# A change to a kernel

A Trainium2 kernel in raw Bass. Each change is traced through the code before it is run; then its result is given, and at the end why.

## The inputs

From the reference program:

~~~python
D_MODEL = 1024
BATCH = 1
SEQ = 512
DEPTH = 1
DEC_BATCH = 8
DEC_SEQ = 4
PAST_LEN = 4096
PAGE_SIZE = 128
RWKV_HEADS = 8
RWKV_HEAD_DIM = 64
RWKV_WIDTH = RWKV_HEADS * RWKV_HEAD_DIM
LORA_W = 64
LORA_A = 64
LORA_V = 32
LORA_G = 128
RWKV_SPLITS = (RWKV_WIDTH, 2 * RWKV_WIDTH, 3 * RWKV_WIDTH, 3 * RWKV_WIDTH + LORA_W, 3 * RWKV_WIDTH + LORA_W + LORA_A)
RWKV_COLS = 3 * RWKV_WIDTH + LORA_W + LORA_A + LORA_G
GN_EPS = RWKV_HEAD_DIM * 1e-5
CONV_WIDTH = 31
CONV_CH = 512
CONV_BUF = CONV_WIDTH - 1
N_MEM = 256
MEM_HEADS = 4
MEM_HEAD_DIM = 128
MEM_WIDTH = MEM_HEADS * MEM_HEAD_DIM
N_BRANCH = 3
OFF_GLU = RWKV_COLS
OFF_Q = OFF_GLU + 2 * CONV_CH
OFF_GATE = OFF_Q + MEM_WIDTH
IN_COLS = OFF_GATE + N_BRANCH * D_MODEL
N_EXPERTS = 128
TOP_K = 8
D_EXPERT = 256
D_SHARED = 256
ROUTED_SCALE = 2.5
MOE_BLOCK = 64
LN_EPS = 1e-5
ALPHA = (2 * DEPTH) ** 0.25
BETA = (8 * DEPTH) ** -0.25
kernel_name = 'rwkv7_conformer_memattn_moe_deepnorm_step'
~~~

The reference program's inputs, by name, type and shape:

~~~text
x_prompt: float32 [1, 512, 1024]
x_sample: float32 [8, 4, 1024]
state_wkv: float32 [1, 8, 8, 64, 64]
state_shift: float32 [1, 8, 1024]
state_conv: float32 [1, 8, 30, 512]
cache_mem_k: float32 [1, 8, 256, 4, 128]
cache_mem_v: float32 [1, 8, 256, 4, 128]
mem_prompt: float32 [1, 256, 1024]
w_in: float32 [1, 1024, 6400]
w_in_vmix: float32 [0, 1024, 32]
mu_shift: float32 [1, 1792]
mu_vmix: float32 [0, 32]
w0: float32 [1, 512]
w_up: float32 [1, 64, 512]
a0: float32 [1, 512]
a_up: float32 [1, 64, 512]
v0: float32 [0, 512]
v_up: float32 [0, 32, 512]
g_up: float32 [1, 128, 512]
k_k: float32 [1, 512]
k_a: float32 [1, 512]
r_k: float32 [1, 8, 64]
lnx_g: float32 [1, 512]
lnx_b: float32 [1, 512]
w_o_a: float32 [1, 512, 1024]
conv_w: float32 [1, 31, 512]
conv_b: float32 [1, 512]
cn_g: float32 [1, 512]
cn_b: float32 [1, 512]
w_o_b: float32 [1, 512, 1024]
w_mem_kv: float32 [1, 1024, 1024]
w_o_c: float32 [1, 512, 1024]
w_out: float32 [1, 1024, 1024]
ln1_g: float32 [1, 1024]
ln1_b: float32 [1, 1024]
ln2_g: float32 [1, 1024]
ln2_b: float32 [1, 1024]
w_router: float32 [1, 1024, 128]
b_router: float32 [1, 128]
w_e1: float32 [1, 128, 1024, 256]
w_e3: float32 [1, 128, 1024, 256]
w_e2: float32 [1, 128, 256, 1024]
w_s1: float32 [1, 1024, 256]
w_s3: float32 [1, 1024, 256]
w_s2: float32 [1, 256, 1024]
~~~

## The kernel

This version passes the check below. Parts that the changes do not touch are left out, as marked.

~~~python
from contextlib import ExitStack
import concourse.bass as bass
from concourse import mybir
F32 = mybir.dt.float32
U32 = mybir.dt.uint32
I32 = mybir.dt.int32
ALU = mybir.AluOpType
ACT = mybir.ActivationFunctionType
AX = mybir.AxisListType
ds = bass.ds
P = 128
D = 1024
KD = D // P
SEQ, BS, TS = 512, 8, 4
# ... lines 15 to 20 left out
HD = 64
CH = 64
# ... lines 23 to 32 left out
NE, TOPK, DE = 128, 8, 256
# ... lines 34 to 41 left out
NTT = len(TILES)
# ... lines 43 to 65 left out
OUT_WKV = OUT_LOAD + 1
OUT_ALL = OUT_WKV + NTT
FRONT_ONLY = ("column_tile_done", "column_banks_free", "column_tile_copied", "half_tile_done", "half_tile_copied",
              "half_tile_shifted", "glu_done", "glu_tail_turned", "glu_tail_copied", "lora_product", "lora_copied",
              "outgate_product", "outgate_copied", "norms_spread", "keys_normed", "bonus_sums", "bonus_done",
              "lora_weights", "mem_loaded", "conv_rows_written", "mem_weights_used", "mem_rows_copied",
              "memory_written", "key_cache_turned", "sample_att", "sample_rows_copied", "restart_ready",
              "sample_scores", "mem_turned", "memT_ready", "kT_turned", "kT_ready", "key_cacheT_ready",
              "key_sums_read", "sample_att_copied", "sprob_ready", "sprob_turned", "sprobT_ready", "probsT_ready",
              "scores_done", "probs_ready", "probs_turned", "att_copied", "att_done", "rate_inputs", "key_squares",
              "key_sums", "outgate_inputs", "key_norms", "bonus_terms", "sample_att_turned", "sample_decay",
              "sample_maxima", "sprob_raw", "maxima", "scores_read", "key_roots", "rates_cumulated",
              "rates_before", "att_zeroed")
LATE = ("experts_picked", "queue_places", "z_product", "z_mean", "z_squares", "z_variance", "z_deviation", "h_rows_ready",
        "h_turned", "h_turned_copied", "router_done", "router_copied", "shared_hidden", "shared_silu", "shared_act",
        "one_hot_ready", "slots_found", "slot_indices_ready", "rows_gathered_0", "rows_gathered_1", "rows_scattered_0",
        "rows_scattered_1", "pair_rows_turned", "pair_rows_copied", "pair_products", "pair_silu", "pair_hidden",
        "hidden_turned", "hidden_copied", "pair_output", "output_scaled_vector", "output_scaled_scalar", "rounds_known",
# ... lines 84 to 90 stand in the diff
    def __init__(self, nc, ctx):
        self.nc, self.ctx, self.sems = nc, ctx, {}
        self.arena = self.sb("arena", [P, ARENA])
        self.ident = self.sb("ident", [P, P])
        self.fold = self.sb("fold", [P, HD])
        self.upper = self.sb("upper", [P, 2, P])
        self.lower = self.sb("lower", [P, P])
        self.ones = self.sb("ones", [P, P])
        self.heads = self.sb("heads", [P, P])
        self.vec = self.sb("vec", [P, N_VEC])
        self.taps = self.sb("taps", [P, TAPS * KW])
        self.slot = self.sb("slot", [P, 2 * SLOTS])
        self.half = self.sb("half", [P, 1])
        self.row = self.sb("row", [P, NTT])
        self.valid = self.sb("valid", [P, 1])
        self.eps = self.sb("eps", [P, 2])
        self.rounds = self.sb("rounds", [P, 1], I32)
        self.index = self.sb("index", [P, 4, 2], U32)
# ... lines 109 to 111 left out
    def sem(self, name):
        name = REUSED.get(name, name)
        if name not in self.sems:
            self.sems[name] = self.nc.alloc_semaphore(name=name)
        return self.sems[name]
# ... lines 117 to 131 left out
def stage_load(nc, m, io):
# ... lines 133 to 145 left out
    for i, (c0, n) in enumerate(TILES):
# ... lines 147 to 156 left out
    with nc.Block() as block:
# ... lines 158 to 183 left out
        def _(pool):
            pool.memset(m.ident[:], 1.0)
            pool.drain()
            pool.affine_select(out=m.ident[:], in_=m.ident[:], compare_op=ALU.is_equal, fill=0.0, base=0,
# ... lines 188 to 195 left out
            pool.memset(m.eps[:, 0:1], GN_EPS)
            pool.memset(m.eps[:, 1:2], LN_EPS)
# ... lines 198 to 222 left out
            for j in range(KW):
                for h in range(2):
                    cols = spread[:, h * HD:(h + 1) * HD]
                    pool.affine_select(out=cols, in_=cols, compare_op=ALU.not_equal, fill=1.0, base=-32 * j - 16 * h,
# ... lines 227 to 234 left out
        def _(pe):
            pe.wait_ge(m.sem("identity_ready"), 1)
            for g, (sem, val, n, sources, _) in enumerate(groups):
# ... lines 238 to 240 left out
                for k, src in enumerate(sources):
                    last = pe.transpose(m.ps[g % 8][:, k * n:(k + 1) * n] if src.shape[1] == P else None,
                                        src, m.ident[0:n, 0:n])
                last.then_inc(s_t, 1)
        @block.vector
        def _(dve):
            for g, (_, _, n, sources, out) in enumerate(groups):
# ... lines 248 to 266 left out
O_SY = O_SV[1] - TS * HD // 2
O_SSTATE = O_WBUF + 1024
O_STMP = O_TOP + 2 * WEXP
# ... lines 270 to 320 left out
def front_programs(m, io):
# ... lines 322 to 342 left out
    up, down, before = m.at(O_UP, KW, SEQ), m.at(O_DOWN, KW, SEQ), cum
# ... lines 344 to 351 left out
    SCALE = float(P) ** -0.5
    sem = m.sem
# ... lines 354 to 362 left out
    def sync(sp):
# ... lines 364 to 405 left out
              .then_inc(sem("conv_rows_written"), 16)
# ... lines 407 to 409 left out
        for q in range(N_STEP):
            r = q // 2
            if q == 1:
                sp.wait_ge(sem("mem_rows_copied"), 4)
                for t in range(MT):
                    for x, name in enumerate(("out_mk", "out_mv")):
# ... lines 416 to 421 left out
            if b is not None:
# ... lines 423 to 425 left out
            if b is not None:
# ... lines 427 to 432 left out
    def gpsimd(pool):
# ... lines 434 to 441 left out
        for h in range(2):
            r = slice(h * HD, (h + 1) * HD)
# ... lines 444 to 449 left out
    def tensor(pe):
# ... lines 451 to 460 left out
        for j in range(KW):
            pe.transpose(m.ps[4][0:BUF, j * P:(j + 1) * P], ext[:, j, SEQ:SEQ + BUF], m.ident[:, :])
        for j in range(KW):
            last = pe.transpose(m.ps[5][0:BS * TS, j * P:(j + 1) * P], new_glu[:, j, :], m.ident[:, :])
# ... lines 465 to 467 left out
        for g in range(4):
            for k in range(4):
                c = 4 * (g % 2) + k
                mm = pe.transpose(m.ps[g][:, k * P:(k + 1) * P], memrow[:, g // 2, c * P:(c + 1) * P], m.ident[:, :])
# ... lines 472 to 491 left out
        def turn_keys():
            pe.wait_ge(sem("mem_rows_copied"), 4)
            for h in range(MH):
                for t in range(MT):
                    mm = pe.transpose(m.ps[2 + h // 2][:, (h % 2) * NM + t * P:(h % 2) * NM + (t + 1) * P],
                                      kvrow[:, t, h * P:(h + 1) * P], m.ident[:, :])
            mm.then_inc(sem("kT_turned"), 1)
        def turn_cache(b):
# ... lines 500 to 512 left out
            for h in range(MH):
                for t in range(MT):
                    mm = pe.transpose(m.ps[2 + h // 2][:, (h % 2) * NM + t * P:(h % 2) * NM + (t + 1) * P],
                                      kcache[b % 2][:, t, h * P:(h + 1) * P], m.ident[:, :])
# ... lines 517 to 526 left out
        def turn_sample(b):
            pe.wait_ge(sem("sprob_ready"), b + 1)
            for t in range(MT):
                mm = pe.transpose(sample_half(b)[:, t * P:(t + 1) * P], sprob[:, b % 2, t * P:(t + 1) * P], m.ident[:, :])
# ... lines 531 to 551 left out
        def turn_probs(h):
            pe.wait_ge(sem("probs_ready"), h + 1)
            for t in range(MT):
                for i in range(4):
                    mm = pe.transpose(m.ps[4 + t][:, i * P:(i + 1) * P], probs[:, i, t * P:(t + 1) * P], m.ident[:, :])
# ... lines 557 to 565 left out
        def attend(q):
# ... lines 567 to 569 left out
            if b is not None:
                turn_cache(b)
            b = piece(q, 2, 3, BS)
            if b is not None:
                sample_scores(b)
            b = piece(q, 3, 3, BS)
            if b is not None:
                turn_sample(b)
            b = piece(q, 4, 3, BS)
            if b is not None:
                sample_values(b)
            h = piece(q, 3, 6, MH)
            if h is not None:
                scores(h)
            h = piece(q, 5, 6, MH)
            if h is not None:
                turn_probs(h)
            h = piece(q, 6, 6, MH)
            if h is not None:
                mix_values(h)
        def prepare(q):
            for g, (at, bank) in enumerate(LORA_AT):
                if at == q:
                    j, r = g // 2, slice(64 * (g % 2), 64 * (g % 2) + 64)
# ... lines 594 to 604 left out
                    for h, (a, b) in enumerate(halves):
# ... lines 606 to 608 left out
            if q == KEY_SUMS_AT:
                pe.wait_ge(sem("key_squares"), 1)
                pe.wait_ge(sem("key_cacheT_ready"), 10)
                for h, (a, b) in enumerate(halves):
# ... lines 613 to 616 left out
            for j, (at, bank) in enumerate(OUTGATE_AT):
                if at == q:
                    if j == 0:
                        pe.wait_ge(sem("outgate_inputs"), 1)
# ... lines 621 to 625 left out
                    for h, (a, b) in enumerate(halves):
# ... lines 627 to 629 left out
            for j, (at, bank) in enumerate(SPREAD_AT):
                if at == q:
# ... lines 632 to 640 left out
                    for h, (a, b) in enumerate(halves):
# ... lines 642 to 644 left out
            for j, (at, bank) in enumerate(BONUS_AT):
                if at == q:
# ... lines 647 to 651 left out
                    for h, (a, b) in enumerate(halves):
# ... lines 653 to 660 left out
        for b in range(BS):
            mm = pe.transpose(m.ps[6 + b // 4][:, (b % 4) * P:(b % 4 + 1) * P], srows[:, b, :], m.ident[:, :])
# ... lines 663 to 667 left out
        for q, src in enumerate((rec, None, key, val, kkey, bkey)):
            if q in (2, 4):
                pe.wait_ge(s_bc, 2 + q // 2)
            for j in range(KW):
                mm = pe.transpose(m.ps[q][0:NS, j * P:(j + 1) * P],
                                  decay_s[:, j, :] if src is None else src[:, j, SEQ:NT], m.ident[:, :])
            mm.then_inc(sem("sample_rows"), 1)
    def scalar(act):
# ... lines 676 to 685 left out
        copy_tiles(0, T_GLU, KW, ACT.Copy)
        copy_tiles(KW, T_GLU + KW, KW, ACT.Sigmoid)
        copy_tiles(N_GLU, T_Q, N_Q, ACT.Copy)
        act.wait_ge(s_gt, 1)
        act.activation(last_rows[0:BUF, 0, :], m.ps[4][0:BUF, :], ACT.Copy)
        act.activation(last_rows[0:BS * TS, 1, :], m.ps[5][0:BS * TS, :], ACT.Copy).then_inc(s_gc, 1)
        for g in range(4):
            act.wait_ge(sem("mem_turned"), g + 1)
            act.activation(memT[:, 4 * (g % 2):4 * (g % 2) + 4, (g // 2) * P:(g // 2 + 1) * P],
                           m.ps[g][:, :].rearrange("p (k n) -> p k n", k=4), ACT.Copy).then_inc(sem("memT_ready"), 1)
        for half in range(2):
            act.wait_ge(sem("mem_weights_used"), 2 * half + 2)
            for t in range(MT):
                act.activation(kvrow[:, t, half * W:(half + 1) * W], m.ps[4 + 2 * half + t][:, :], ACT.Copy)\
                   .then_inc(sem("mem_rows_copied"), 1)
        def copy_half(q):
# ... lines 702 to 706 left out
            act.activation(tmp[r % 2][:, 1 + a:1 + b], m.ps[h][:, 0:HALF], ACT.Copy)
            act.activation(proj[:, t, 1 + a:1 + b], m.ps[h][:, 0:HALF], ACT.Copy, scale=one_mu[:, t - T_RW:t - T_RW + 1])\
               .then_inc(s_hev, 1)
        def attend(q):
            if q == 0:
                act.wait_ge(sem("kT_turned"), 1)
                for g in range(2):
                    act.activation(kT[:, 2 * g:2 * g + 2, :], m.ps[2 + g][:, :].rearrange("p (k n) -> p k n", k=2), ACT.Copy)\
                       .then_inc(sem("kT_ready"), 1)
            b = piece(q, 1, 3, BS)
            if b is not None:
                act.wait_ge(sem("key_cache_turned"), b + 1)
                for g in range(2):
                    act.activation(kcT[b % 2][:, 2 * g:2 * g + 2, :], m.ps[2 + g][:, :].rearrange("p (k n) -> p k n", k=2),
                                   ACT.Copy).then_inc(sem("key_cacheT_ready"), 1)
            b = piece(q, 2, 3, BS)
            if b is not None:
                act.wait_ge(sem("sample_maxima"), b + 1)
                act.activation(sprob[:, b % 2, :], sample_half(b), ACT.Exp, bias=sstat[:, 0, b:b + 1], scale=SCALE,
                               accum_out=sstat[:, 2, b:b + 1]).then_inc(sem("sprob_raw"), 1)
            b = piece(q, 3, 3, BS)
            if b is not None:
                act.wait_ge(sem("sprob_turned"), b + 1)
                act.activation(sprobT[:, b % 2].rearrange("p t n -> p (t n)"), sample_half(b), ACT.Copy)\
                   .then_inc(sem("sprobT_ready"), 1)
            b = piece(q, 4, 3, BS)
            if b is not None:
                act.wait_ge(sem("sample_att"), b + 1)
                act.activation(srows[:, b, :], sample_half(b)[:, 0:P], ACT.Copy).then_inc(sem("sample_att_copied"), 1)
            h = piece(q, 3, 6, MH)
            if h is not None:
                act.wait_ge(sem("maxima"), h + 1)
                for i in range(4):
                    last = act.activation(probs[:, i, :], m.ps[4 + i // 2][:, (i % 2) * NM:(i % 2 + 1) * NM], ACT.Exp,
                                          bias=stats[:, i:i + 1], scale=SCALE, accum_out=stats[:, 8 + i:9 + i])
                last.then_inc(sem("scores_read"), 1)
            h = piece(q, 5, 6, MH)
            if h is not None:
                act.wait_ge(sem("probs_turned"), h + 1)
                for t in range(MT):
                    act.activation(probsT[:, t, :], m.ps[4 + t][:, :], ACT.Copy).then_inc(sem("probsT_ready"), 1)
            h = piece(q, 6, 6, MH)
            if h is not None:
                act.wait_ge(sem("att_done"), h + 1)
                if h == 0:
                    act.wait_ge(sem("conv_rows_written"), 16 * (1 + BS))
                act.activation(att[:, h, 0:SEQ], m.ps[6][:, :], ACT.Copy).then_inc(sem("att_copied"), 1)
        def prepare(q):
# ... lines 755 to 758 left out
                act.activation(proj[:, T_G, 1:PW], proj[:, T_G, 1:PW], ACT.Sigmoid).then_inc(sem("outgate_inputs"), 1)
            for g, (at, bank) in enumerate(LORA_AT):
                if at == q:
                    j, out, vec = g // 2, (rate, agate)[g % 2], (V_W0, V_A0)[g % 2]
                    act.wait_ge(s_lora, g + 1)
                    for h, (a, b) in enumerate(halves):
                        last = act.activation(out[:, j, a:b], m.ps[bank + h][:, 0:HALF], ACT.Sigmoid,
                                              bias=m.vec[:, vec + j:vec + j + 1])
                    last.then_inc(s_lc, 1)
            for j, (at, bank) in enumerate(OUTGATE_AT):
                if at == q:
                    act.wait_ge(s_g, j + 1)
                    for h, (a, b) in enumerate(halves):
                        last = act.activation(outg[:, j, a:b], m.ps[bank + h][:, 0:HALF], ACT.Copy)
                    last.then_inc(s_gcop, 1)
            if q == KEY_SUMS_AT + 2:
                act.wait_ge(sem("key_sums_read"), 1)
                act.activation(norm, norm, ACT.Sqrt).then_inc(sem("key_roots"), 1)
            if q == N_STEP - 3:
                act.wait_ge(sem("sample_scores"), BS)
                act.wait_ge(sem("att_copied"), MH)
                for h in range(MH):
                    act.activation(q_in[:, h, 0:SEQ], att[:, h, 0:SEQ], ACT.Copy)
# ... lines 782 to 798 left out
        for g in range(2):
            act.wait_ge(sem("sample_att_turned"), g + 1)
            at = SEQ + 4 * SB * g
            for h in range(MH):
                act.activation(sample_cols(q_in[:, h, at:at + 4 * SB]),
                               m.ps[6 + g][:, :].rearrange("p (b c) -> p b c", b=4)[:, :, (h + 1) * WIN - TS:(h + 1) * WIN],
                               ACT.Copy)
        for q in range(6):
            act.wait_ge(sem("sample_rows"), q + 1)
            act.activation(rows[0:NS, q, :], m.ps[q][0:NS, :], ACT.Copy).then_inc(sem("sample_rows_copied"), 1)
    def vector(dve):
# ... lines 810 to 831 left out
        for j in range(KW):
            cols = sample_cols(conv[:, j, SEQ:NT])
            dve.tensor_scalar(cols, cols, m.vec[:, V_CB + j:V_CB + j + 1], None, ALU.add)
# ... lines 835 to 850 left out
        def maxima(q):
            h = piece(q, 3, 6, MH)
            if h is not None:
# ... lines 854 to 862 left out
            if b is not None:
# ... lines 864 to 869 left out
        def normalise(q):
            h = piece(q, 3, 6, MH)
            if h is not None:
# ... lines 873 to 879 left out
            if b is not None:
# ... lines 881 to 885 left out
        def spread_product(j, bank):
            dve.wait_ge(s_back, j + 1)
            for h, (a, b) in enumerate(halves):
# ... lines 889 to 892 left out
        def bonus(j):
            dve.wait_ge(s_bonus, j + 1)
            for h, (a, b) in enumerate(halves):
                last = dve.tensor_tensor(agate[:, j, a:b], m.ps[BONUS_AT[j][1] + h][:, 0:HALF], val[:, j, a:b], ALU.mult)
            last.then_inc(s_bc, 1)
        def prepare(q):
            j = piece(q, 6, 2, KW)
            if j is not None:
# ... lines 901 to 906 left out
            if q == KEY_SUMS_AT:
                dve.wait_ge(sem("key_sums"), 1)
                for h, (a, b) in enumerate(halves):
# ... lines 910 to 915 left out
            if j is not None:
# ... lines 917 to 929 left out
            for j, (at, bank) in enumerate(SPREAD_AT):
# ... lines 931 to 943 left out
            if j is not None:
# ... lines 945 to 947 left out
            if j is not None:
# ... lines 949 to 970 left out
def wkv_programs(m, io):
# ... lines 972 to 975 left out
    up, down, before = m.at(O_UP, KW, SEQ), m.at(O_DOWN, KW, SEQ), m.at(O_BEFORE, KW, NT)
# ... lines 977 to 991 left out
    LEVELS = 6
    heads = [slice(h * HD, (h + 1) * HD) for h in range(2)]
    sem = m.sem
# ... lines 995 to 1014 left out
    sy, st, stmp = m.at(O_SY, TS, R32), m.at(O_SSTATE, R32, HD), m.at(O_STMP, 8, HD)
    def sync(sp):
        sp.wait_ge(sem("sample_vectors_out"), 96)
        vectors = io["sample_vectors"].rearrange("h (b s) q i -> (h b) (s q i)", s=SB)
        for v in range(2):
# ... lines 1020 to 1022 left out
            for h in range(8):
                sp.dma_start(st[64 * v + 8 * h:64 * v + 8 * h + 8].rearrange("p a b -> p (a b)"),
                             io["state_wkv"][0, :, h, v * R32:(v + 1) * R32, :].rearrange("b v k -> b (v k)"))\
                  .then_inc(sem("sample_in"), 16)
    def gpsimd(pool):
# ... lines 1028 to 1036 left out
        def sample_step(t):
# ... lines 1038 to 1040 left out
            for g in range(4):
                rows = slice(8 * g, 8 * g + 8)
                s = st[:, rows, :]
# ... lines 1044 to 1079 left out
        for v in range(2):
            for h in range(8):
                pool.dma_start(io["out_wkv_s"][0, :, h, v * R32:(v + 1) * R32, :].rearrange("b v k -> b (v k)"),
                               st[64 * v + 8 * h:64 * v + 8 * h + 8].rearrange("p a b -> p (a b)"))\
                    .then_inc(sem("sample_states_out"), 16)
        pool.wait_ge(sem("sample_states_out"), 16 * 16)
    def tensor(pe):
# ... lines 1087 to 1090 left out
        def chunk(n, u):
# ... lines 1092 to 1101 left out
            for lv in range(LEVELS):
                for p in range(KW):
# ... lines 1104 to 1114 left out
                    cols = 128 if lv < LEVELS - 2 else 64
                    last = product(out[:, 0:cols], g[:, 2, :], g[:, 0:2].rearrange("p q t -> p (q t)")[:, 0:cols],
# ... lines 1117 to 1140 left out
        for p in range(KW):
            last = pe.transpose(m.ps[KW][0:HD, p * P:(p + 1) * P], state[:, p, :], m.ident[:, :])
        last.then_inc(sem("state_turned"), 1)
    def scalar(act):
        def values(n, u):
            act.activation(vvec[u], val[:, :, ds(n * CH, CH)], ACT.Copy).then_inc(s_v, 1)
        def chunk(n, u, more):
            if more:
                values(n + 1, 1 - u)
            for lv in range(LEVELS - 1):
                for p in range(KW):
                    act.wait_ge(s_sq, 24 * n + KW * lv + p + 1)
                    first = 1 if lv < LEVELS - 2 else 2
                    act.activation(grown[(lv + 1) % 2][:, p, first:3].rearrange("p q t -> p (q t)"),
                                   level_bank(p, lv)[:, first * HD:3 * HD], ACT.Copy).then_inc(s_na, 1)
            for p in range(KW):
                act.wait_ge(s_u, 4 * n + p + 1)
                act.activation(rhs[:, p, :], a(p)[:, 0:64], ACT.Copy, scale=-1.0).then_inc(s_un, 1)
            for p in range(KW):
                act.wait_ge(s_sa, 4 * n + p + 1)
                act.activation(sa[:, p, :], a(p)[:, 64:128], ACT.Copy).then_inc(s_sac, 1)
            for p in range(KW):
                act.wait_ge(s_y, 4 * n + p + 1)
                act.activation(yout[:, p, ds(n * CH, CH)], b(p)[:, 0:64], ACT.Copy).then_inc(s_yc, 1)
# ... lines 1165 to 1168 left out
        act.activation(sout[0:HD].rearrange("p a b -> p (a b)"), m.ps[KW][0:HD, :], ACT.Copy).then_inc(sem("state_rows"), 1)
# ... lines 1170 to 1172 left out
    def vector(dve):
        def vectors(n, u, x):
            cols = ds(n * CH, CH)
            if x == 0:
                dve.tensor_tensor(qri[u][:, :, 0, :], kkey[:, :, cols], before[:, :, cols], ALU.mult)
            elif x == 1:
                dve.tensor_tensor(bvec[u], bkey[:, :, cols], up[:, :, cols], ALU.mult)
            elif x == 2:
                dve.tensor_tensor(qri[u][:, :, 1, :], rec[:, :, cols], down[:, :, cols], ALU.mult)
            else:
                dve.tensor_tensor(kvec[u], key[:, :, cols], up[:, :, cols], ALU.mult).then_inc(s_bd, 1)
# ... lines 1184 to 1227 left out
def load_w13(sp, m, io, e, buf, sem):
    w = m.at(O_WEXP[buf], 3, 2 * D)
    for x, name in enumerate(("w_e1", "w_e3")):
# ... lines 1231 to 1239 left out
def merge_programs(m, io):
# ... lines 1241 to 1254 left out
    sem = m.sem
# ... lines 1256 to 1258 left out
    I = KD // 2
    halves = [slice(h * HALF, (h + 1) * HALF) for h in range(2)]
    prompt = [slice(h * SEQ // 2, (h + 1) * SEQ // 2) for h in range(2)]
    def sample_bank():
        return m.ps[0][:, 0:KW * NS].rearrange("p (j n) -> p j n", j=KW)
    def sync(sp):
# ... lines 1265 to 1271 left out
        for x in range(3):
# ... lines 1273 to 1279 left out
            if x == 2:
                for y, name in enumerate(("w_s1", "w_s3")):
# ... lines 1282 to 1289 left out
    def tensor(pe):
# ... lines 1291 to 1342 left out
        for j in range(KW):
            mm = pe.transpose(m.ps[0][:, j * 32:(j + 1) * 32], syrow[0:32, j * P:(j + 1) * P], m.ident[0:32, 0:32])
# ... lines 1345 to 1365 left out
    def scalar(act):
# ... lines 1367 to 1373 left out
        for i in range(I):
# ... lines 1375 to 1379 left out
            for h in range(2):
                if i == 0:
                    last = act.activation(cdev[:, halves[h]], m.ps[h][:, 0:HALF], ACT.Copy, scale=-1.0 / W)
                elif i == 1:
                    for j in range(KW):
                        last = act.activation(means[:, j, prompt[h]], m.ps[2 * j + h][:, 0:SEQ // 2], ACT.Copy, scale=-1.0 / HD)
                elif i == 2:
                    last = act.activation(cdev[:, halves[h]], m.ps[h][:, 0:HALF], ACT.Sqrt, scale=1.0 / W, bias=m.eps[:, 1:2])
                else:
                    for j in range(KW):
                        last = act.activation(ysq[:, j, prompt[h]], m.ps[2 * j + h][:, 0:SEQ // 2], ACT.Sqrt, scale=1.0 / HD,
                                              bias=m.eps[:, 0:1])
# ... lines 1392 to 1395 left out
        for j in range(KW):
            last = act.activation(conv[:, j, :], conv[:, j, :], ACT.Silu, scale=m.vec[:, V_CG + j:V_CG + j + 1],
                                  bias=m.vec[:, V_CBB + j:V_CBB + j + 1])
        last.then_inc(sem("conv_ready"), 1)
        for i in range(I):
            for u in range(2):
                step(1, i, u)
                if (i, u) == (2, 0):
                    act.wait_ge(sem("sample_sums"), 1)
                    act.activation(sdev, sample_bank(), ACT.Copy, scale=-1.0 / HD).then_inc(sem("sample_means"), 1)
                if (i, u) == (3, 0):
                    act.wait_ge(sem("sample_sums"), 2)
                    act.activation(sdev, sample_bank(), ACT.Sqrt, scale=1.0 / HD, bias=m.eps[:, 0:1])\
# ... lines 1409 to 1412 left out
    def vector(dve):
# ... lines 1414 to 1430 left out
        def finish(j, cols):
            dve.tensor_scalar(yv[:, j, cols], yv[:, j, cols], m.vec[:, V_LG + j:V_LG + j + 1], m.vec[:, V_LB + j:V_LB + j + 1],
                              ALU.mult, ALU.add)
            dve.drain()
            dve.tensor_tensor(yv[:, j, cols], yv[:, j, cols], bonus[:, j, cols], ALU.add)
            dve.drain()
            dve.tensor_tensor(yv[:, j, cols], yv[:, j, cols], outg[:, j, cols], ALU.mult)
# ... lines 1438 to 1461 left out
        for i in range(I):
            for u in range(2):
# ... lines 1464 to 1469 left out
                else:
                    finish(i, slice(0, SEQ))
# ... lines 1472 to 1482 left out
                if (i, u) == (3, 0):
# ... lines 1484 to 1488 left out
                    for j in range(KW):
                        finish(j, slice(SEQ, NT))
# ... lines 1491 to 1502 left out
O_BR = O_WR + D
O_MSTAT = O_BR + NE
O_SCORE = O_MSTAT + 64
O_WEXP = (O_TOP, O_TOP + WEXP, 0, WEXP)
AHEAD = 2
NEP = NE + 2 * AHEAD
O_PLACE = O_SCORE + NTT * NE
O_HT = O_MERGED + KD * NT
O_INFO = O_HT + KD * NT
O_LN = O_INFO + NTT * NEP * 3
assert O_PLACE + NTT * NEP <= O_MERGED and O_LN + 2 * D <= O_TOP
# ... lines 1514 to 1517 left out
O_REST = O_PLACE + NTT * NEP
O_PICK = O_REST + NTT * NE
assert O_PICK + 3 * NE <= O_MERGED
O_SMALLS = O_LN + 2 * D
assert O_SMALLS + 8 * NTT + 32 <= O_TOP
O_OH = O_TOP + 2 * WEXP
O_GATES = O_OH + 2 * NTT * P
assert O_GATES + 4 <= ARENA
O_XG = 2 * WEXP
O_XTE = O_XG + 2 * D
assert O_XTE + 2 * KD * P <= O_WS[0]
O_YG = O_SSIL + 2 * THIRD
O_HE = O_YG + 2 * D
O_SE = O_HE + DE
O_HTE = O_SE + DE
assert O_HTE + DE <= O_HT
O_RES = O_XTE + 2 * KD * P
O_W2S = O_RES + NTT * D
O_ALPHA = O_W2S + 2 * D
O_FOLD32 = O_ALPHA + P
assert O_FOLD32 + BS * TS <= O_PLACE
O_HSAM = O_SSIL
O_FOLD64 = O_HSAM + KD * BS * TS
assert O_FOLD64 + HD <= O_YG
O_CSTAT, O_CJUNK = O_PLACE, O_INFO
PART = 2 * D
O_LOW = ((O_HT, O_HT + PART), (O_WEXP[0], O_WEXP[0] + PART), (O_WEXP[1], O_WEXP[1] + PART),
         (O_WEXP[0] + 2 * PART, O_WEXP[1] + 2 * PART))
O_MID = tuple((O_WEXP[x] + y * PART, O_WEXP[x] + y * PART + D) for x in (2, 3) for y in (0, 1))
O_HIGH = tuple((o, o + D) for o in (O_WEXP[2] + 2 * PART, O_WEXP[3] + 2 * PART, O_XG, O_XTE))
O_SPART = O_W2S
assert O_HT + 2 * PART <= O_INFO
RES_ROWS = [P] * (NTT - 1) + [BS * TS]
LAST = (0, 1, 2, 3, NTT - 1)
ABSENT = 4096.0
MAX_ROUNDS = (BS * TS + SEQ + SLOTS - 1) // SLOTS
NP = NE // 2
EARLY_GROUPS = ((0, 0, 3), (0, 1, 7), (0, 2, 6))
def mix_programs(m, io):
    merged, hT = m.at(O_MERGED, KD, NT), m.at(O_HT, KD, NT)
    wout, xr, z = m.at(O_WOUT, KD, D), m.at(O_XROWS, 2, D), m.at(O_LNZ, 2, D)
    lnp, junk, wr = m.at(O_LN, 2, D), m.at(O_JUNK, D), m.at(O_WR, KD, NE)
    ws = [m.at(o, KD, DE) for o in O_WS]
    sact, ssil = m.at(O_SACT, 2, NT), m.at(O_SSIL, 2, THIRD)
    ssam = m.at(O_SSAM, 2, BS * TS)
    stats, score = m.at(O_MSTAT, NTT, 8), m.at(O_SCORE, NTT, NE)
    place, info, bias = m.at(O_PLACE, NTT, NEP), m.at(O_INFO, NTT, NEP, 3), m.at(O_BR, NE)
    picked, counts, rest = m.at(O_OH, NTT, NE), m.at(O_OH + NTT * NE, NTT, NE), m.at(O_REST, NTT, NE)
# ... lines 1566 to 1573 left out
    sem = m.sem
    s_pick, s_pos = sem("experts_picked"), sem("queue_places")
    s_z, s_mean, s_sq = sem("z_product"), sem("z_mean"), sem("z_squares")
    s_var, s_dev, s_h = sem("z_variance"), sem("z_deviation"), sem("h_rows_ready")
    s_ht0, s_hc0, s_rt, s_rc = sem("h_turned"), sem("h_turned_copied"), sem("router_done"), sem("router_copied")
    s_sh, s_ss, s_sa = sem("shared_hidden"), sem("shared_silu"), sem("shared_act")
    s_oh, s_slot, s_idx = sem("one_hot_ready"), sem("slots_found"), sem("slot_indices_ready")
    s_in = [sem(f"rows_gathered_{v}") for v in range(2)]
    s_out = [sem(f"rows_scattered_{v}") for v in range(2)]
    s_t, s_xt = sem("pair_rows_turned"), sem("pair_rows_copied")
    s_gu, s_sil, s_hid = sem("pair_products"), sem("pair_silu"), sem("pair_hidden")
    s_ht, s_hc, s_y = sem("hidden_turned"), sem("hidden_copied"), sem("pair_output")
    s_yv, s_ya = sem("output_scaled_vector"), sem("output_scaled_scalar")
    s_w13 = [sem(f"expert_w13_{v}") for v in range(2)]
    s_w2 = [sem(f"expert_w2_{v}") for v in range(2)]
    s_rounds = sem("rounds_known")
    res, w2s, spart = m.at(O_RES, NTT, D), m.at(O_W2S, 2, D), m.at(O_SPART, PART)
    alpha, hsam = m.at(O_ALPHA, P), m.at(O_HSAM, KD, BS * TS)
    fold32, fold64 = m.at(O_FOLD32, BS * TS), m.at(O_FOLD64, HD)
    fstats, fjunk = m.at(O_CSTAT, NTT, 8), m.at(O_CJUNK, D)
    s_bp, s_base = sem("base_product"), sem("base_copied")
# ... lines 1595 to 1601 stand in the diff
    def z_bank(i, h):
        n = TILES[i][1]
        at = HD * h if n <= HD else 0
        return m.ps[2 * (i % 2) + h][at:at + n, :]
    def final_bank(i, h):
        return m.ps[2 * (i % 4) + h]
    def rounds(eng):
        eng.wait_ge(s_rounds, 1)
        return eng.value_load(m.rounds[0:1, 0:1], min_val=1, max_val=MAX_ROUNDS)
    def sync(sp):
        sp.wait_ge(sem("x_again_1"), 16)
        for e in (2, 3):
            prefetch_expert(sp, m, io, e)
        for i, (c0, n) in enumerate(TILES):
            if i == NTT - 1:
                sp.wait_ge(s_z, NTT)
                for e in (0, 1):
                    prefetch_expert(sp, m, io, e)
# ... lines 1620 to 1622 left out
        for x, name in enumerate(("ln2_g", "ln2_b")):
            sp.dma_start(lnp[:, x, :], io[name][0:1, :].to_broadcast([P, D])).then_inc(sem("ln2_loaded"), 16)
# ... lines 1625 to 1642 left out
        def ranks(i, place, first, n, s):
            for a in range(2):
                t0 = TILES[i][0] + a * HD
                sp.dma_start(m.arena[:, place[i][a]:place[i][a] + n // 2 * D],
                             routed[t0:t0 + HD, first:first + n, :].rearrange("t (x k) d -> t x (k d)", x=2)).then_inc(s[i], 16)
        def low(i):
            ranks(i, O_LOW, 0, 4, s_low)
        def high(i):
            ranks(i, O_HIGH, 6, 2, s_high)
        sp.wait_ge(s_base, 2 * NTT + 17)
# ... lines 1653 to 1669 left out
        sp.dma_start(spart, io["routed_rows"][SEQ * TOPK:NT * TOPK].rearrange("(b y k) d -> y b (k d)", b=BS, k=2)[4:4 * SB])\
          .then_inc(sem("sample_ranks_loaded"), 16)
        for g, i in enumerate(LAST):
            c0, n = TILES[i]
            sp.wait_ge(s_y_out, g + 1)
            if i < NTT - 1:
                sp.dma_start(io["out_y_p"][0, c0:c0 + n, :], res[:, i, :]).then_inc(sem("outputs_written"), 16)
            else:
                sp.dma_start(io["out_y_s"].rearrange("b t d -> (b t) d"), res[0:BS * TS, i, :])\
                  .then_inc(sem("outputs_written"), 16)
        sp.wait_ge(sem("outputs_written"), 16 * OUT_ALL)
    def gpsimd(pool):
        pool.memset(score[:, NTT - 1, :], 1.0).then_inc(sem("score_zeroed"), 1)
        for x, name in enumerate(("ln1_g", "ln1_b")):
# ... lines 1684 to 1686 left out
        for i, (c0, n) in enumerate(TILES):
# ... lines 1688 to 1726 left out
    def tensor(pe):
# ... lines 1728 to 1739 left out
        def turn_h(i):
# ... lines 1741 to 1744 left out
            for k in range(KD):
                mm = pe.transpose(m.ps[4 + k // 4][:, (k % 4) * n:(k % 4 + 1) * n], z[0:n, i % 2, k * P:(k + 1) * P],
                                  m.ident[0:n, 0:n])
# ... lines 1748 to 1767 left out
            pe.wait_ge(s_sa, i + 3)
            shared_half(0, 1, i * THIRD, O_HT - 4 * THIRD, 7)
            shared_half(1, 1, i * THIRD, O_HT - 4 * THIRD, 7).then_inc(s_sh, 1)
        def base(t, h):
            n, cols = RES_ROWS[t], slice(t * P, (t + 1) * P)
            bank = m.ps[7][0:n, :]
            for j in range(2):
                pe.matmul(bank, sact[:, j, cols] if n == P else ssam[:, j, :], w2s[:, j, h * 512:(h + 1) * 512],
                          start=(j == 0), stop=False)
            for k in range(4):
                mm = pe.matmul(bank[:, k * P:(k + 1) * P], hT[:, 4 * h + k, cols] if n == P else hsam[:, 4 * h + k, :], alpha,
                               start=False, stop=(k == 3))
            mm.then_inc(s_bp, 1)
        def fold(i, place, n, s):
            pe.wait_ge(s[i], 32)
            for h in range(2):
                for k in range(n):
                    for a in range(2):
# ... lines 1786 to 1793 stand in the diff
            for i in range(NTT):
                mm = pe.matmul(p_slot[:, 0:6], onehot[:, v, i].rearrange("p e s -> p (e s)"),
                               info[:, i, ds(2 * n, 2), :].rearrange("p e x -> p (e x)"), start=(i == 0), stop=(i == NTT - 1))
            mm.then_inc(s_slot, 1)
        def turn(v):
            for c in range(KD):
                mm = pe.transpose(p_turn[c // 4][:, (c % 4) * P:(c % 4 + 1) * P], xg[:, v, c::KD], m.ident[:, :])
            mm.then_inc(s_t, 1)
        first, second = range(KD // 2), range(KD // 2, KD)
        pe.wait_ge(sem("w_out_loaded"), 32)
        product(0, range(KD))
        product(1, range(KD))
        turn_h(0)
        pe.wait_ge(sem("router_loaded"), 16)
        for i in range(2, NTT):
            product(i, first)
            route(i - 2)
            product(i, second)
            turn_h(i - 1)
# ... lines 1813 to 1844 left out
        with pe.Fori(0, count) as r:
            with pe.Fori(0, NP // 2) as i:
                for v in range(2):
# ... lines 1848 to 1858 left out
                    for j in range(2):
                        mm = pe.transpose(p_ht[:, j * P:(j + 1) * P], hid[:, j::2], m.ident[:, :])
# ... lines 1861 to 1867 left out
                        for h in range(2):
                            for t in range(2):
                                mm = pe.matmul(p_y[h][t * S:(t + 1) * S, :], hidT[:, j, t * S:(t + 1) * S],
                                               w2[2 * v + t][:, j, h * 512:(h + 1) * 512], start=(j == 0), stop=(j == 1))
                    mm.then_inc(s_y, 1)
                    with pe.If((NP // 2) * r + i < 13):
                        if v == 0:
                            with pe.If(i < 7):
                                with pe.If(i > 3):
                                    shared_late(i)
                        with pe.If(i > 7):
                            pe.wait_ge(s_base, 2 * i + (v + 1))
                            for t in range(NTT):
                                with pe.If(i < 9 + t):
                                    with pe.If(i > 7 + t):
                                        base(t, v)
        pe.wait_ge(s_idx, NP * count + 3)
        pe.wait_ge(s_xt, NP * count + 1)
# ... lines 1886 to 1902 stand in the diff
            n = TILES[i][1]
            act.wait_ge(s_mean, i + 1)
            act.activation(junk[0:n, :], z[0:n, i % 2, :], ACT.Square, bias=stats[0:n, i, 3:4], accum_out=stats[0:n, i, 4:5])\
               .then_inc(s_sq, 1)
        def root(i):
            n = TILES[i][1]
            act.wait_ge(s_var, i + 1)
            act.activation(stats[0:n, i, 6:7], stats[0:n, i, 5:6], ACT.Sqrt).then_inc(s_dev, 1)
        def copy_h(i):
            c0, n = TILES[i]
            act.wait_ge(s_ht0, i + 1)
            for g in range(2):
                last = act.activation(hT[:, 4 * g:4 * g + 4, c0:c0 + n],
                                      m.ps[4 + g][:, 0:4 * n].rearrange("p (k n) -> p k n", k=4), ACT.Copy)
            last.then_inc(s_hc0, 1)
        def scores(i):
            n = TILES[i][1]
            act.wait_ge(s_rt, i + 1)
            act.activation(score[0:n, i, :], m.ps[6 + i % 2][0:n, 0:NE], ACT.Sigmoid).then_inc(s_rc, 1)
        def copy_turned(g, v):
            act.wait_ge(s_t, g + 3)
            for x in range(2):
                last = act.activation(xt[:, v, 4 * x:4 * x + 4, :], p_turn[x][:, :].rearrange("p (c s) -> p c s", c=4), ACT.Copy)
# ... lines 1926 to 1948 left out
        count = rounds(act)
        with act.Fori(0, count) as r:
            with act.Fori(0, NP // 4) as i:
                for u in range(4):
                    n = 4 * i + u
                    act.wait_ge(s_gu, NP * r + n + 1)
                    act.activation(sil, p_gu[:, 0:DE], ACT.Silu).then_inc(s_sil, 1)
                    copy_turned(NP * r + n + 1, 1 - u % 2)
                    act.wait_ge(s_y, NP * r + n + 1)
                    act.wait_ge(s_out[u % 2], (16 * NP // 2) * r + 32 * i + 16 * (u // 2) + 16)
                    act.activation(yg[:, u % 2, 512:D], p_y[1][:, :], ACT.Copy, scale=gates[:, u:u + 1]).then_inc(s_ya, 1)
                    if u == 0:
                        with act.If((NP // 4) * r + i < 4):
                            with act.If(i > 1):
                                act.wait_ge(s_sh, 2 * i + 1)
                                act.activation(ssil[:, 1, :], m.ps[7][:, 0:THIRD], ACT.Silu).then_inc(s_ss, 1)
                    if u == 2:
                        with act.If((NP // 4) * r + i < 3):
# ... lines 1967 to 1976 stand in the diff
        slot5 = m.slot[:, 0:S].rearrange("p (a e s) -> p a e s", a=1, e=1).to_broadcast([P, NTT, 2, S])
        def one_hot(n, v):
            at = place[:, :, ds(2 * n, 2)].rearrange("p a (e o) -> p a e o", o=1).to_broadcast([P, NTT, 2, S])
            dve.tensor_tensor(onehot[:, v], slot5, at, ALU.is_equal).then_inc(s_oh, 1)
        def slots_out(g, w):
            dve.wait_ge(s_slot, g + 1)
            for t in range(2):
                rows = slice(t * S, (t + 1) * S)
                dve.tensor_copy(gates[rows, w:w + 1], p_slot[rows, 3 * t + 2:3 * t + 3])
                last = dve.tensor_scalar(m.index[rows, w, :], p_slot[rows, 3 * t:3 * t + 2], FAR, None, ALU.add)
            last.then_inc(s_idx, 1)
        def shared_product(g, j, cols, bank):
            dve.wait_ge(s_ss, g + 1)
            dve.tensor_tensor(sact[:, j, cols], m.ps[bank][:, THIRD:2 * THIRD], ssil[:, g % 2, :], ALU.mult)\
               .then_inc(s_sa, 5 if g == 2 else 1)
        def third(x):
            return slice(x * THIRD, (x + 1) * THIRD)
        den, scale, rows8 = small[:, 0:NTT], small[:, 8:8 + NTT], small[:, 16:16 + NTT]
        def mean(i):
            n = TILES[i][1]
            x, zi, st = xr[0:n, i % 2, :], z[0:n, i % 2, :], stats[0:n, i, :]
# ... lines 1998 to 2002 left out
            for h in range(2):
                cols = slice(h * 512, (h + 1) * 512)
                dve.scalar_tensor_tensor(out=zi[:, cols], in0=x[:, cols], scalar=ALPHA, in1=z_bank(i, h),
                                         op0=ALU.mult, op1=ALU.add, accum_out=st[:, h:h + 1])
            dve.drain()
            dve.tensor_tensor(st[:, 2:3], st[:, 0:1], st[:, 1:2], ALU.add)
            dve.drain()
            dve.tensor_scalar(st[:, 3:4], st[:, 2:3], -1.0 / D, None, ALU.mult).then_inc(s_mean, 1)
        def norm(i):
            n = TILES[i][1]
            zi, st = z[0:n, i % 2, :], stats[0:n, i, :]
            dve.wait_ge(s_sq, i + 1)
            dve.tensor_scalar(st[:, 5:6], st[:, 4:5], 1.0 / D, LN_EPS, ALU.mult, ALU.add).then_inc(s_var, 1)
            dve.scalar_tensor_tensor(out=zi, in0=zi, scalar=st[:, 3:4], in1=lnp[0:n, 0, :], op0=ALU.add, op1=ALU.mult)
            dve.wait_ge(s_dev, i + 1)
            dve.reciprocal(st[:, 7:8], st[:, 6:7])
            dve.drain()
            dve.scalar_tensor_tensor(out=zi, in0=zi, scalar=st[:, 7:8], in1=lnp[0:n, 1, :], op0=ALU.mult, op1=ALU.add)\
               .then_inc(s_h, 1)
        def pick(i):
            dve.wait_ge(s_rc, i + 1)
            dve.tensor_tensor(sel, score[:, i, :], bias, ALU.add)
# ... lines 2025 to 2038 left out
        def weigh(i):
            dve.scalar_tensor_tensor(out=gated, in0=picked[:, i, :], scalar=1.0, in1=score[:, i, :],
                                     op0=ALU.mult, op1=ALU.mult, accum_out=den[:, i:i + 1])
# ... lines 2042 to 2071 left out
        dve.tensor_tensor(place[:, 0:4, 0:NE], m.ps[4][:, :].rearrange("p (a n) -> p a n", a=4), rest[:, 0:4, :], ALU.add)
        dve.wait_ge(s_pos, 2)
        dve.tensor_tensor(place[:, 4, 0:NE], m.ps[5][:, 0:NE], rest[:, 4, :], ALU.add)
# ... lines 2075 to 2081 left out
        dve.tensor_scalar(place[:, :, NE:NEP], place[:, :, 0:NEP - NE], -float(S), None, ALU.add)
# ... lines 2083 to 2092 left out
        def shared_samples():
# ... lines 2094 to 2098 left out
            last = dve.tensor_reduce(fold64, m.ident[:, :].rearrange("p (n x) -> p n x", x=2), AX.X, ALU.add)
            last.then_inc(s_base, 17)
        dve.tensor_scalar(alpha, m.ident[:, :], ALPHA, None, ALU.mult)
        dve.tensor_reduce(fold32.rearrange("p (b t) -> p b t", b=BS),
                          m.ident[:, :].rearrange("p (t x b) -> p b t x", t=TS, x=4), AX.X, ALU.add)
        count = rounds(dve)
        with dve.Fori(0, count) as r:
            with dve.Fori(0, NP // 4) as i:
                for u in range(4):
# ... lines 2108 to 2118 left out
                    with dve.If((NP // 4) * r + i < (7 if u < 2 else 6)):
                        if u == 0:
                            with dve.If(i < 4):
                                with dve.If(i > 1):
                                    dve.wait_ge(s_ss, 2 * i + 1)
                                    dve.tensor_tensor(m.arena[:, ds(2 * THIRD * i + (O_SACT + NT - 4 * THIRD), THIRD)],
                                                      m.ps[7][:, THIRD:2 * THIRD], ssil[:, 1, :], ALU.mult).then_inc(s_sa, 1)
                                with dve.If(i > 2):
                                    shared_samples()
                        if u == 2:
                            with dve.If(i < 3):
                                with dve.If(i > 1):
                                    dve.wait_ge(s_ss, 6)
                                    dve.tensor_tensor(sact[:, 1, third(1)], m.ps[7][:, THIRD:2 * THIRD], ssil[:, 0, :], ALU.mult)\
                                       .then_inc(s_sa, 1)
                        with dve.If(i > 3):
                            dve.wait_ge(s_bp, 4 * i + (u + 1))
                            dve.tensor_copy(m.arena[:, ds(2 * D * i + (O_RES - 8 * D + 512 * u), 512)], m.ps[7][:, :])\
                               .then_inc(s_base, 1)
            for v in range(2):
                dve.wait_ge(s_out[v], (16 * NP // 2) * r + 16 * NP // 2 + 16)
# ... lines 2140 to 2170 stand in the diff
    wkv_sync, wkv_gpsimd, wkv_tensor, wkv_scalar, wkv_vector = wkv_programs(m, io)
    merge_sync, merge_tensor, merge_scalar, merge_vector = merge_programs(m, io)
    mix_sync, mix_gpsimd, mix_tensor, mix_scalar, mix_vector = mix_programs(m, io)
    s_cleared, s_seen = m.sem("front_semaphores_cleared"), m.sem("clearing_seen")
    s_written, s_merged, s_sig = m.sem("outputs_written"), m.sem("tile_merged"), m.sem("gates_ready")
    with nc.Block() as block:
        @block.sync
        def _(sp):
            front_sync(sp)
            wkv_sync(sp)
            merge_sync(sp)
            sp.wait_ge(s_cleared, 1)
            sp.sem_inc(s_seen, 1)
            mix_sync(sp)
        @block.gpsimd
        def _(pool):
            front_gpsimd(pool)
            wkv_gpsimd(pool)
# ... lines 2189 to 2263 left out
~~~

## The check

Each version is built for the chip and then run in the instruction-level simulator with its race detector on. The run must end, and the outputs must be finite and agree with the reference within bounds. A version can fail by a data race, a semaphore race, a deadlock, NaN or inf, wrong values, a read of memory that it has not written, or a refusal by the build. The simulator fills memory that was never written with NaN and refuses most reads of bytes that still belong to an earlier tile.

## Change 1, to the kernel above

~~~diff
--- before.py
+++ after.py
@@ -84,7 +84,7 @@
         "base_product", "base_copied", "low_ranks_loaded_0", "low_ranks_loaded_1", "low_ranks_loaded_2",
         "low_ranks_loaded_3", "middle_ranks_loaded_0", "middle_ranks_loaded_1", "middle_ranks_loaded_2",
         "middle_ranks_loaded_3", "high_ranks_loaded_0", "high_ranks_loaded_1", "high_ranks_loaded_2",
-        "high_ranks_loaded_3", "ranks_added", "final_mean", "final_squares", "final_variance", "final_deviation",
+        "high_ranks_loaded_3", "ranks_added", "final_sums", "final_mean", "final_squares", "final_variance", "final_deviation",
         "final_rows")
 REUSED = dict(zip(LATE, FRONT_ONLY))
 class Memory:
@@ -1595,7 +1595,8 @@
     s_low = [sem(f"low_ranks_loaded_{i}") for i in range(NTT - 1)]
     s_mid = [sem(f"middle_ranks_loaded_{i}") for i in range(NTT - 1)]
     s_high = [sem(f"high_ranks_loaded_{i}") for i in range(NTT - 1)]
-    s_all, s_fmean, s_fsq = sem("ranks_added"), sem("final_mean"), sem("final_squares")
+    s_all, s_fsum, s_fmean, s_fsq = (
+        sem("ranks_added"), sem("final_sums"), sem("final_mean"), sem("final_squares"))
     s_fvar, s_fdev, s_y_out = sem("final_variance"), sem("final_deviation"), sem("final_rows")
     S = SLOTS
     p_slot, p_turn, p_gu, p_ht, p_y = m.ps[0], m.ps[1:3], m.ps[3], m.ps[4], m.ps[5:7]
@@ -1786,8 +1787,12 @@
                         part = m.at(place[i][a], n * D)
                         mm = pe.matmul(final_bank(i, h)[a * HD:(a + 1) * HD, :], fold64,
                                        part[:, k * D + h * 512:k * D + (h + 1) * 512],
-                                       start=(place is O_LOW and k == 0), stop=(place is O_HIGH))
+                                       start=False, stop=(place is O_HIGH))
             return mm
+        def summed(i):
+            n = RES_ROWS[i]
+            for h in range(2):
+                pe.matmul(final_bank(i, h)[0:n, :], m.ident[0:n, 0:n], res[0:n, i, h * 512:(h + 1) * 512], start=True, stop=False)
         def find_slots(g, n, v):
             pe.wait_ge(s_oh, g + 1)
             pe.wait_ge(s_idx, g + 1)
@@ -1886,17 +1891,22 @@
         pe.wait_ge(s_hc, NP * count)
         pe.wait_ge(s_yv, NP * count + 1)
         pe.wait_ge(s_ya, NP * count + 1)
+        pe.wait_ge(s_base, 2 * NTT + 17)
+        for i in range(NTT - 1):
+            summed(i)
         for i in range(NTT - 1):
             fold(i, O_LOW, 2, s_low)
         for i in range(NTT - 1):
             fold(i, O_MID, 1, s_mid)
+        for i in range(NTT - 1):
             fold(i, O_HIGH, 1, s_high).then_inc(s_all, 1)
-        pe.wait_ge(s_fmean, 1)
+        pe.wait_ge(s_fsum, 1)
+        summed(NTT - 1)
         pe.wait_ge(sem("sample_ranks_loaded"), 16)
         for h in range(2):
             for k in range(2):
                 mm = pe.matmul(final_bank(NTT - 1, h)[0:BS * TS, :], fold32,
-                               spart[:, k * D + h * 512:k * D + (h + 1) * 512], start=(k == 0), stop=(k == 1))
+                               spart[:, k * D + h * 512:k * D + (h + 1) * 512], start=False, stop=(k == 1))
         mm.then_inc(s_all, 1)
     def scalar(act):
         def square(i):
@@ -1967,10 +1977,15 @@
                             with act.If(i > 1):
                                 act.wait_ge(s_sh, 6)
                                 act.activation(ssil[:, 0, :], m.ps[7][:, 0:THIRD], ACT.Silu).then_inc(s_ss, 1)
+        act.activation(fjunk[:, 0:1], m.eps[:, 1:2], ACT.Sqrt)
         for g, i in enumerate(LAST):
-            n, st = RES_ROWS[i], fstats[0:RES_ROWS[i], i, :]
+            n, st, zi = RES_ROWS[i], fstats[0:RES_ROWS[i], i, :], res[0:RES_ROWS[i], i, :]
+            act.wait_ge(s_all, g + 1)
+            for h in range(2):
+                last = act.activation(zi[:, h * 512:(h + 1) * 512], final_bank(i, h)[0:n, :], ACT.Copy, accum_out=st[:, h:h + 1])
+            last.then_inc(s_fsum, 1)
             act.wait_ge(s_fmean, g + 1)
-            act.activation(fjunk[0:n, :], res[0:n, i, :], ACT.Square, bias=st[:, 3:4], accum_out=st[:, 4:5]).then_inc(s_fsq, 1)
+            act.activation(fjunk[0:n, :], zi, ACT.Square, bias=st[:, 3:4], accum_out=st[:, 4:5]).then_inc(s_fsq, 1)
             act.wait_ge(s_fvar, g + 1)
             act.activation(st[:, 6:7], st[:, 5:6], ACT.Sqrt).then_inc(s_fdev, 1)
     def vector(dve):
@@ -2140,31 +2155,26 @@
                 dve.wait_ge(s_in[v], (16 * NP // 2) * r + 16 * NP // 2 + 16)
             dve.tensor_scalar(place, place, -float(S), None, ALU.add)
             dve.drain()
-        def final_mean(g, i):
-            n, st, zi = RES_ROWS[i], fstats[0:RES_ROWS[i], i, :], res[0:RES_ROWS[i], i, :]
-            dve.wait_ge(s_all, g + 1)
-            for h in range(2):
-                cols = slice(h * 512, (h + 1) * 512)
-                dve.scalar_tensor_tensor(out=zi[:, cols], in0=zi[:, cols], scalar=1.0, in1=final_bank(i, h)[0:n, :],
-                                         op0=ALU.mult, op1=ALU.add, accum_out=st[:, h:h + 1])
-            dve.drain()
+        def final_mean(g):
+            st = fstats[0:RES_ROWS[LAST[g]], LAST[g], :]
+            dve.wait_ge(s_fsum, g + 1)
             dve.tensor_tensor(st[:, 2:3], st[:, 0:1], st[:, 1:2], ALU.add)
             dve.drain()
             dve.tensor_scalar(st[:, 3:4], st[:, 2:3], -1.0 / D, None, ALU.mult).then_inc(s_fmean, 1)
-        def final_norm(g, i):
+        dve.wait_ge(sem("ln2_loaded"), 32)
+        final_mean(0)
+        for g, i in enumerate(LAST):
             n, st, zi = RES_ROWS[i], fstats[0:RES_ROWS[i], i, :], res[0:RES_ROWS[i], i, :]
             dve.wait_ge(s_fsq, g + 1)
             dve.tensor_scalar(st[:, 5:6], st[:, 4:5], 1.0 / D, LN_EPS, ALU.mult, ALU.add).then_inc(s_fvar, 1)
             dve.scalar_tensor_tensor(out=zi, in0=zi, scalar=st[:, 3:4], in1=lnp[0:n, 0, :], op0=ALU.add, op1=ALU.mult)
+            if g < NTT - 1:
+                final_mean(g + 1)
             dve.wait_ge(s_fdev, g + 1)
             dve.reciprocal(st[:, 7:8], st[:, 6:7])
             dve.drain()
             dve.scalar_tensor_tensor(out=zi, in0=zi, scalar=st[:, 7:8], in1=lnp[0:n, 1, :], op0=ALU.mult, op1=ALU.add)\
                .then_inc(s_y_out, 1)
-        dve.wait_ge(sem("ln2_loaded"), 32)
-        for g, i in enumerate(LAST):
-            final_mean(g, i)
-            final_norm(g, i)
     return sync, gpsimd, tensor, scalar, vector
 def stage_front_to_experts(nc, m, io):
     front_sync, front_gpsimd, front_tensor, front_scalar, front_vector = front_programs(m, io)
~~~

### Trace

1. The hunks in order.
 - Name table: adds `"final_sums"` to `LATE`, so later `REUSED` pairings shift by one.
 - Handles: adds `s_fsum`.
 - PE helpers: `fold` now always has `start=False`. New `summed(i)` multiplies identity by `res` into `final_bank(i, h)` with `start=True`.
 - PE tail: wait on `s_base`, `summed` for tiles 0..3, low/mid/high folds in separate loops, and the wait for tile 4 moved from `s_fmean` to `s_fsum`.
 - ACT: an early Sqrt writes `fjunk[:, 0:1]`. Per tile, ACT waits `s_all`, copies two banks to `res` with `accum_out` into `st[:, 0:2]`, and increments `s_fsum`.
 - DVE: loses the bank reads and the `s_all` wait; `final_mean(g)` starts at `s_fsum`, and `final_mean(g + 1)` runs inside the normalisation of g.

2. Are there enough front names for the longer `LATE`? Counting `FRONT_ONLY` gives 60. `LATE` had 53 (ending at `final_rows`) and now has 54. `zip` therefore still pairs every late name. `final_rows` moves from `sample_maxima` to `sprob_raw`. The clearing lines are left out; nothing printed shows that they miss a name.

3. Who last used banks 0..7 before `summed(0..3)` writes them? Bank 0 is `p_slot`, read before `s_idx >= NP*count + 3`. Banks 1 and 2 are covered by `s_xt`, bank 4 by `s_hc`, 5 and 6 by `s_yv` and `s_ya`. Bank 3 feeds the hidden rows that precede `s_hc`. Bank 7 is read by the DVE `tensor_copy` that increments `s_base`. Its increments are 17 from `shared_samples` plus 10 copies = 27 = `2 * NTT + 17`, and PE now waits for exactly 27. That wait also covers the writes of `res`, which `summed` reads.

4. Do the flags give the right sum? `summed(0)` sets `start=True` over 128 partitions and 512 columns, one bank per h. On trn2 this clears the bits of all four quadrants, overwrites, and sets them, as the Trainium skill's PSUM page describes. The folds then write partitions 0..63 and 64..127 with `start=False` and add. The old order restarted each half; the new one must not, and does not. For tile 4, `ident[0:32, 0:32]` and `res[0:32, 4, ...]` open banks 0 and 1, and `fold32` adds. `base` already mixes a whole-bank start with partial accumulations. Operands are fp32 in SBUF, 512 columns, legal for PE.

5. Are banks 0 and 1 free for tile 4? `pe.wait_ge(s_fsum, 1)` is met by ACT's second copy of tile 0. ACT executes in order, and its first copy precedes it. Bank reuse is ordered.

6. Can the tail deadlock? g = 0: `s_all` 1, ACT gives `s_fsum` 1, DVE gives `s_fmean` 1, ACT gives `s_fsq` 1, DVE gives `s_fvar` 1 before waiting for `s_fsum` 2. ACT sees `s_fvar` 1, gives `s_fdev` 1, enters g = 1 and gives `s_fsum` 2. g = 3: DVE waits for `s_fsum` 5, which needs `s_all` 5; PE only needs `s_fsum` 1 and the sample DMA. g = 4: no further mean. The cycle never closes on itself.

7. In-place `res`: ACT writes `res[i]` after `s_all`, after PE read it in `summed(i)`. The DVE update follows `s_fsq`, and ACT's Square was the last reader. Ordered.

8. Does the early Sqrt harm `info`? `O_CJUNK` is `O_INFO`, so it writes word 0 of `info`, pair n = 0. The prologue that reads it and the exact look-ahead calls are left out; `AHEAD = 2` with `NEP = NE + 2 * AHEAD` suggests that loop reads begin past pair 0. This is not decided by the printed lines, though ACT's waits on `s_y` and `s_t` place it after early PE work.

9. Who else touches the bytes of `fstats`? `O_CSTAT` is `O_PLACE`, so `fstats` (5 × 8 = 40 words) lies on the first words of `place` (5 × 132 = 660 words). At the end of each round, DVE does:
 `dve.tensor_scalar(place, place, -float(S), None, ALU.add)` then `dve.drain()`.
 It reads and writes all 660 words, in the last round too.
 In the old code DVE itself wrote `st[:, 0:2]` later on its queue, and ACT's first write into the region, `st[:, 4:5]`, came after `s_fmean`, a DVE increment later than the drain. Now ACT writes `st[:, 0:1]` and `st[:, 1:2]` right after `act.wait_ge(s_all, 1)`.

10. Is there any chain from that DVE instruction to ACT's first write? `s_all` comes from PE, whose DVE conditions in the tail are `s_idx`, `s_hc`, `s_yv` and `s_base`. `s_base` gets its 27th increment in round 0 at i = 8. The others count loop work at NP per round plus constants. The DVE lines after the inner loop are printed in full: waits on `s_out` and `s_in`, the `tensor_scalar`, the drain, then `wait_ge(ln2_loaded)` and `final_mean(0)`, whose first act is `wait_ge(s_fsum, 1)`. No increment stands between the update and that wait. `s_fsum` itself comes after ACT's write. The left-out sync waits cannot help, since DVE has signalled nothing to wait on.

11. Could an earlier round cover it? With count = 2, the update of round 0 is ordered by later `s_oh` increments, but the last round's never is; with count = 1 the only one is unordered. The drain holds only DVE's own queue. The rank DMAs make ACT late in practice, but DVE's `s_out` waits are met by the same scatters, and time is not an order. The overlap is exact: words `O_PLACE + 0` and `+ 1` for tile 0.

12. The forecast. Banks, flags, semaphore counts and the tail handshake hold. The one clear fault is the unordered pair in SBUF: DVE's final read-modify-write of `place` against ACT's `accum_out` into `fstats` at the same words. It needs no rare path, since every run has a last round. A race report is expected before any numeric comparison; the values would probably be right. The remaining doubt is how the detector judges accesses that are far apart in time.

Verdict before the run: it fails with a data race (chance of passing: 12 in 100).

### Result

The version failed with a data race.

~~~text
RaceCondition: Single-core race (core 0)
WRITE(arena) without proper synchronization with prior op WRITE(arena) which is DVE instruction #1452, but this WRITE is only synchronized with DVE instructions through #1451.
Prior Instruction I-8978 : DVE TensorScalarPtr wait:S[conv_rows_written]>=R[DVE_tmp_8972] out=[dt.float32@arena_set+23722:[[51976, 128], [1, 660]]] in=[dt.float32@arena_set+23722:[[51976, 128], [1, 660]], -64] op0=AluOpType.add reverse0=False op1=AluOpType.bypass reverse1=False apply_transpose=False is_tensor_scalar_addr=False is_scalar_tensor_tensor=False is_tensor_tensor_scan=False negate_second_output=False 
Current Instruction I-7105 : ACT Activation wait:S[outgate_inputs]>=1 out=[dt.float32@arena_set+16384:[[51976, 128], [1, 512]], dt.float32@arena_set+23722:[[51976, 128], [1, 1]]] in=[dt.float32@bank0_set:[[512, 128], [1, 512]], 0, 1, 0] func=ActivationFunctionType.Copy 
~~~

## Trying a fix

Steps 9 to 11 found it: the prior write, DVE #1452 (I-8978), covers 660 words from 23722; ACT's I-7105 writes accumulator word 23722 for tile 0, ordered only through #1451. A repair must make ACT wait for the last `place` update, signalled by that update.

~~~diff
--- before.py
+++ after.py
@@ -1979,4 +1979,5 @@
                                 act.activation(ssil[:, 0, :], m.ps[7][:, 0:THIRD], ACT.Silu).then_inc(s_ss, 1)
         act.activation(fjunk[:, 0:1], m.eps[:, 1:2], ACT.Sqrt)
+        act.wait_ge(s_base, count + 2 * NTT + 17)
         for g, i in enumerate(LAST):
             n, st, zi = RES_ROWS[i], fstats[0:RES_ROWS[i], i, :], res[0:RES_ROWS[i], i, :]
@@ -2154,5 +2155,5 @@
                 dve.wait_ge(s_out[v], (16 * NP // 2) * r + 16 * NP // 2 + 16)
                 dve.wait_ge(s_in[v], (16 * NP // 2) * r + 16 * NP // 2 + 16)
-            dve.tensor_scalar(place, place, -float(S), None, ALU.add)
+            dve.tensor_scalar(place, place, -float(S), None, ALU.add).then_inc(s_base, 1)
             dve.drain()
         def final_mean(g):
~~~

`s_base` reaches 27 within round 0, before any `place` update, and then gains one per round, so ACT's wait for `count + 27` includes the last update. Earlier waits need at most 27 among the printed ones, and the extra increments follow on the same queue. DVE's round end needs nothing from ACT's tail, so no cycle arises. The remaining risk is a second fault in the tail past this report, such as tile 4's reuse of banks 0 and 1. Chance of passing: 86 in 100.

The patched version passed the check.

The run confirms the order: the message is gone and the outputs agree; the patched version was not run on a chip. The patch cures the fault, since each update of `place` now carries its own increment and ACT's wait counts one per round. It gives up one overlap: ACT's first copy may no longer run beside DVE's round end. The run does not show how many rounds it took, so `count` above 1 is not proven. The count of 27 also takes it that no left-out line increments `s_base`, and that its reused semaphore is cleared in lines left out. The try's "must" is too strict: an increment on the drain after the update would also order the two writes, and `fstats` at bytes of its own would need no such order.

## Why change 1 failed

The deciding rule comes from the code and the message: before an engine writes bytes that another engine wrote, it must wait, directly or through other engines, on an increment that fires once the first write is complete, or later. The Trainium skill's architecture page calls unsynchronised access by independent engines a real hazard; on a chip a late update could overwrite the sums.

Before the change DVE wrote the two sums itself, and ACT's first write followed `s_fmean`, incremented after the update.

The trace in hindsight. The trace's forecast was right. Steps 9 and 10 decided it, naming both instructions and the missing increment. Step 10 is false in "27th increment in round 0 at i = 8": the DVE copies run for i = 4 and 5 with all four u, and for i = 6 with u below 2, 8 + 2 = 10, so the last is at i = 6, u = 1. The total of 27 and the conclusion stand. The result settles the doubt in step 12 about distance in time: the detector reports the pair. On step 8, the patched version keeps the early write to `fjunk` and passed, so the check found no harm in it; the prologue that reads `info` is still left out. Step 3's account of bank 3 also leans partly on left-out lines.

To carry over. When a first write moves from one engine to another, look up what else lies at those bytes and find an increment that fires once the old engine's last access is complete, or later, and that reaches the new writer; if the bytes are shared and there is none, add one or move the data. A drain on the old engine's queue that carries no increment is not such a signal.
